# A change to a kernel

A Trainium2 kernel in raw Bass. Each change is traced through the code before it is run; then its result is given, and at the end why.

## The inputs

From the reference program:

~~~python
D_MODEL = 1024
BATCH = 1
SEQ = 256
DEPTH = 1
N_HEADS_ATTN = 8
HEAD_DIM = 64
D_ATTN = N_HEADS_ATTN * HEAD_DIM
Q_BLOCK = 128
D_SSM = D_MODEL // 2
SSM_GROUP = 16
N_SSM_GROUPS = D_SSM // SSM_GROUP
SSM_STATE = 64
DT_MIN = 1e-3
DT_MAX = 1e-1
N_EXPERT_GROUPS = 4
EXPERTS_PER_GROUP = 8
N_EXPERTS = N_EXPERT_GROUPS * EXPERTS_PER_GROUP
TOP_K = 2
D_EXPERT = D_MODEL // 4
D_IN_PROJ = 3 * D_ATTN + N_HEADS_ATTN + D_SSM + 2 * D_MODEL
EPS = 1e-6
NEG_INF = -1e30
DEPTH_2 = 2
N_MIXERS = 2
MEM_LEN = 256
MEM_HEADS = 4
MEM_WIDTH = MEM_HEADS * HEAD_DIM
MIX_WIDTH = D_MODEL - MEM_WIDTH
CONV_WIDTH = 31
MOBA_HEADS = MIX_WIDTH // HEAD_DIM
MOBA_BLOCK = 256
MOBA_TOPK = 3
Q_CHUNK = 64
N_GROUPS = 4
EXPERT_TOPK = 2
D_EXPERT_2 = 512
LN_EPS = 1e-5
DEEPNORM_ALPHA = (2 * DEPTH_2) ** 0.25
DEEPNORM_BETA = (8 * DEPTH_2) ** -0.25
N_CONV_LAYERS = (DEPTH_2 + 1) // 2
N_MOBA_LAYERS = DEPTH_2 // 2
_drawn_inputs = setup_inputs
def setup_inputs(seed=0):
    out = dict(first_inputs(seed))
    for name, value in second_inputs(seed + 1).items():
        if name != "x":
            out[name + "_2"] = value
    return out
def setup_inputs(seed=0):
    import zlib
    import numpy as np
    out = dict(_drawn_inputs(seed))
    spreads = {}
    factors = {'norm_mix_g': 3.116,
     'q_norm_g': 8.0,
     'k_norm_g': 5.363,
     'ssm_A_re': 64.0,
     'ssm_B_re': 3.074,
     'ssm_C_re': 2.871,
     'b_router_group': 12.714,
     'b_router_expert': 14.719,
     'conv_dw_b_2': 5.36,
     'conv_ln_g_2': 74.06,
     'conv_ln_b_2': 71.112,
     'b_rg_2': 7.703,
     'b_re_2': 21.683,
     'norm_ffn_g': 3.304}
    for name, (base, spread) in spreads.items():
        noise = np.random.default_rng([zlib.crc32(name.encode()), seed]).standard_normal(out[name].shape)
        drawn = base * np.exp(spread * noise) if base else spread * noise
        out[name] = __import__('jax').numpy.asarray(drawn.astype(out[name].dtype))
    for name, factor in factors.items():
        out[name] = (out[name] * factor).astype(out[name].dtype)
    return out
~~~

## The kernel

This version passes the check below. Parts that the changes do not touch are left out, as marked.

~~~python
from contextlib import ExitStack
import numpy as np
import concourse.bass as bass
from concourse import mybir
ALU = mybir.AluOpType
ACT = mybir.ActivationFunctionType
AX = mybir.AxisListType
F32 = mybir.dt.float32
I32 = mybir.dt.int32
P = 128
D = 1024
KD = D // P
T = 256
TH = T // P
HD = 64
NE, NG, EPG = 32, 4, 8
NR = NG + NE
TOP_K = 2
GROUP = {"e1": 4, "e2": 2, "e3": 2}
CAPS = {e: P // x for e, x in GROUP.items()}
STEPS = {e: NE // x for e, x in GROUP.items()}
# ... lines 22 to 25 left out
BLOCK = 32
NJ = 16
NQ = 4
HALF_T = 128
LEVELS = 7
SIGMOID_AT = 8
SHARED = 5
KEYS_AT, VALUES_AT = 2, 3
TAPS = 31
# ... lines 35 to 42 stand in the diff
NBUF1 = 4
ALPHA = (2 * 2) ** 0.25
MASKED = -1e30
TWO_PI_HI = 6.28125
TWO_PI_LO = 2 * np.pi - 6.28125
ROUND = 1.5 * 2 ** 23
SIN_MAX = 3.1415925
VEC = {}
_n = 0
for _name, _w in (("mix_g", KD), ("qg", 1), ("kg", 1), ("a_re", NJ), ("a_im", NJ), ("log_dt", NJ),
                  ("d_skip", NQ), ("dw_b", MT), ("ln_g", MT), ("ln_b", MT), ("dw_w", MT * TAPS),
# ... lines 54 to 56 left out
NVEC = _n
# ... lines 58 to 62 left out
FIRST_LOADS = {"e1": (0, 1, 2, 3, 4, 5, 6, 7, 8, 9, 10, 11), "e2": (3, 4, 5, 0, 2, 1), "e3": (1, 2, 3, 4, 0, 5)}
# ... lines 64 to 67 left out
def _build(ctx, nc, ins, out):
    def sb(name, shape, dt=F32):
        return ctx.enter_context(nc.sbuf_tensor(name, shape, dt))
    sems = {}
    def flag(name):
        if name not in sems:
            sems[name] = ctx.enter_context(nc.semaphore(name))
        return sems[name]
    ring = sb("ring", [P, NSLOT, SLOT])
    ring_flat = ring[:, :, :].rearrange("p s n -> p (s n)")
    x_sb = sb("x_sb", [P, TH, D])
    xT = sb("xT", [P, KD, T])
    ident = sb("ident", [P, P])
    ones_row = sb("ones", [P, 2 * P])
    ones = ones_row[:, 0:P]
    before = sb("before", [P, P])
    mask = sb("mask", [P, TH, T])
    no_sum = sb("no_sum", [P, 512], mybir.dt.bfloat16)
    col_id = sb("col_id", [P, NIDS])
    vec = sb("vec", [P, NVEC])
    rows = sb("rows", [P, 2, D])
    head_sel = rows[:, 0, :].rearrange("p (h t) -> p h t", h=8)
    nF = sb("nF", [P, T])
    mem_k = sb("mem_k", [P, 2, T])
    mem_v = sb("mem_v", [P, TH, 256])
    wr = sb("wr", [P, KD, NR])
    brow = sb("brow", [P, 8 + 3 * NR])
    small = sb("small", [P, 256])
    ovf = sb("ovf", [P, 2 * NOVF + 2], I32)
    split = sb("split", [P, NE // 2], I32)
    slot_id = sb("slot_id", [P, 2, P])
    group_in = sb("group_in", [P, TH, NG])
    expert_in = sb("expert_in", [P, TH, NE])
    arena = sb("arena", [P, 15360])
    def at(off, *dims):
        n = int(np.prod(dims))
        a = arena[:, off:off + n]
        if len(dims) == 1:
            return a
        names = "abcd"[:len(dims)]
        return a.rearrange(f"p ({' '.join(names)}) -> p {' '.join(names)}",
                           **{c: d for c, d in zip(names[:-1], dims[:-1])})
    V = lambda name: vec[:, VEC[name][0]:VEC[name][1]]
# ... lines 111 to 115 left out
    mixedT = at(4096, KD, T)
# ... lines 117 to 125 left out
    b_rows = ring[:, 4, 0:1024].rearrange("p (c q s) -> p c q s", c=2, q=NQ)
    c_cols = ring[:, 4, 1024:2048].rearrange("p (c j n) -> p c j n", c=2, j=NJ)
    P_buf = rows[:, :, :].rearrange("p a (b t) -> p (a b) t", b=4)
    PT_buf = sb("PT_buf", [P, 2, T])
    gatez = at(0, MT, T)
    hpad = at(2048, MT, PAD + T)
    conv = at(3840, MT, T)
    sq = at(5376, MT, T)
# ... lines 134 to 140 stand in the diff
    qz3m = at(6144, 4, T)
    xh = at(0, TH, D)
    S = at(2048, 2, TH, P)
    Sw = at(2560, 2, TH, P)
    SwT = at(3072, T)
    xg = at(3328, 2, KD, P)
    sg = at(5376, 512)
    hT = at(5888, 4, P)
# ... lines 149 to 158 left out
    w_memv = at(10880, KD, 256)
    gain = rows[:, 0, :]
    mem_tok = at(9216, TH, D)
    memT = at(13312, KD, T)
    wf = sb("wf", [P, KD, 8])
    e_tab = sb("e_tab", [P, LEVELS + 1, 2, NJ])
    ssm_s = sb("ssm_s", [P, 16, NJ])
# ... lines 166 to 201 left out
    psum = ctx.enter_context(nc.psum_tensor("psum", [P, 8, 512], F32))
    bank_full = [flag(f"bank_full{b}") for b in range(8)]
    bank_free = [flag(f"bank_free{b}") for b in range(8)]
    plan, uses = {}, [0] * 8
    def use(name, bank):
        plan[name] = (bank, uses[bank])
# ... lines 208 to 255 left out
        use((name + "rank",), 7)
    plan_moe("e1")
    before_moe = {"e1": list(uses)}
    use(("memk",), 5)
    use(("memv",), 6)
    plan_turn("x2T", 4)
    use(("qm2",), 4)
# ... lines 263 to 269 stand in the diff
    for n in range(4):
        use(("res2", n), 2 + n)
    plan_moe("e2")
    before_moe["e2"] = list(uses)
    plan_turn("x3T", 4)
    use2("qm3")
    for th in range(TH):
# ... lines 277 to 289 left out
    def open_bank(pe, *name):
        b, m = plan[name]
        if m:
            pe.wait_ge(bank_free[b], m)
        return b
    def close_bank(ins, *name):
        ins.then_inc(bank_full[plan[name][0]], 1)
    def full(eng, *name):
        b, m = plan[name]
        eng.wait_ge(bank_full[b], m + 1)
        return psum[:, b, :]
    def read_out(ins, *name):
        ins.then_inc(bank_free[plan[name][0]], 1)
    def evacuated(eng, *name):
        b, m = plan[name]
# ... lines 305 to 311 left out
    for n in range(3):
        last_use[f"c{n}"] = ("conv", 2 * n + 1)
# ... lines 314 to 318 left out
    for part, (names, width) in enumerate(zip(STREAM, (3, NSLOT, NSLOT))):
        for n, c in enumerate(names):
            s = PLACES[part][n % width]
# ... lines 322 to 331 left out
    def load_chunk(sp, c):
        s, _, prior = where[c]
# ... lines 334 to 340 left out
    def chunk(pe, c, inner):
        s, before_, _ = where[c]
        pe.wait_ge(loaded[2 * s], 16 * (before_ + 1))
        return ring[:, s, :].rearrange("p (k n) -> p k n", n=inner)
    def moe_slots(e, u):
        if e == "e1":
            return [(hs, 2, u) for hs in (6, 7, 8, 9, 10, 11, 0, 1, 4, 5, 2, 3)]
        return [(2 * w, 2, u) for w in range(6)]
# ... lines 349 to 355 stand in the diff
        "vec": ["x_ms", "h_tok", "ssm_adt", "ssm_angle", "ssm_powers2", "powers_im5", "powers_im6", "ssm_state0",
                "ssm_state1", "qk_ms", "f_abs", "qk_tok", "logf"] + [f"ssm_state{n}" for n in range(2, 2 * NQ)] + ["y_ssm", "x1_0", "x1_1", "x1_ms0", "e1_tok0", "x1_2", "x1_3", "x1_ms1", "e1_tok1a", "e1_tok"] + moe_steps("e1")
        + ["x2_0", "x2"] + [f"glu_in{n}" for n in range(MT)] + ["conv_done", "conv_off0", "conv_off2", "conv_off4", "conv_var"]
        + normed("ln21", "e2") + moe_steps("e2") + ["ln22_var0", "ln22_var1", "x3_0", "x3"] + normed("ln31", "e3") + moe_steps("e3")
        + ["ln32_var0", "ln32_var1", "x_final0", "x_final"],
# ... lines 361 to 367 stand in the diff
        assert milestones[who][said[who]] == name, (name, milestones[who][said[who]])
        said[who] += 1
        eng.sem_inc(finished[who], 1)
    def after(eng, who, name):
        eng.wait_ge(finished[who], milestones[who].index(name) + 1)
    per_step = {"S": 2, "gathA": 1, "gathB": 1, "xgA": 1, "xgB": 1, "silu": 1, "h": 1, "T": 1, "hT": 1, "Sw": 1, "SwT": 1,
                "down": 1, "outA": 1, "outB": 1, "scattered": 1}
    ahead = ("S", "gathA", "gathB", "xgA", "xgB")
    def before_layer(e, name):
        return sum(per_step[name] * (STEPS[x] + (name in ahead)) for x in GROUP if x < e)
    SEED = 1
    def moe_wait(eng, e, name, value):
        eng.wait_ge(flag("moe_" + name), value + (before_layer(e, name) + SEED))
    heads_before = {"at1": 0, "at2": 8, "at3m": 12, "at3": 16}
# ... lines 382 to 389 left out
    def _(sp):
        sp.dma_start(x_sb[:, :, :], ins["x"].rearrange("(h p) d -> p h d", p=P)).then_inc(flag("x_loaded"), 16)
        sp.dma_start(vec[:, :], ins["vec"]).then_inc(small_sem, 16)
# ... lines 393 to 395 left out
        for jj in range(4):
            r = slice(32 * jj, 32 * jj + 32)
            for c_ in range(2):
                own = ins["b_blk"][c_].rearrange("p (q j) s -> p q j s", q=NQ)[r, :, jj, :]
                sp.dma_start(b_rows[r, c_, :, :], own).then_inc(flag("b_loaded"), 16)
# ... lines 401 to 403 left out
        for part, e in enumerate(("e1", "e2", "e3")):
            if part == 0:
                full(sp, "y", NQ - 1)
            base = moe_used[e]
            X = GROUP[e]
            last = STEPS[e] // 2 - 1
            def load_group(u, step, i):
                for w, (hs, per, at_u) in enumerate(moe_slots(e, u)):
                    sp.wait_ge(used[hs], i * per + (base[hs] + at_u + SEED))
# ... lines 413 to 427 left out
            with sp.If(n > 0):
                with sp.Fori(0, n) as k:
                    for w, (hs, per, _) in enumerate(moe_slots(e, 0)):
                        expert = sp.value_load(ovf[0:1, bass.ds(k * X + (NOVF + w % X), 1)], min_val=0, max_val=NE - 1)
                        sp.wait_ge(used[hs], moe_used[e][hs] + STEPS[e] // 2 * per + SEED)
# ... lines 433 to 439 left out
        for th, name in enumerate(("x_final0", "x_final")):
            after(sp, "vec", name)
# ... lines 442 to 444 left out
    def _(po):
        made = flag("pool_made")
        n = [0]
        def step(ins_):
            n[0] += 1
            ins_.then_inc(made, 1)
            po.wait_ge(made, n[0])
        step(po.memset(ident[:, :], 0.0))
        step(po.affine_select(out=ident[:, :], in_=ident[:, :], compare_op=ALU.not_equal, fill=1.0, base=0,
                              pattern=[[-1, P]], channel_multiplier=1))
        finish(po, "pool", "ident")
        step(po.memset(no_sum[:, :], 0.0))
        finish(po, "pool", "no_sum")
        step(po.memset(ones_row[:, :], 1.0))
        step(po.memset(before[:, :], 1.0))
        step(po.affine_select(out=before[:, :], in_=before[:, :], compare_op=ALU.is_gt, fill=0.0, base=0,
                              pattern=[[1, P]], channel_multiplier=-1))
        step(po.memset(mask[:, :, :], 0.0))
        for h in range(TH):
            step(po.affine_select(out=mask[:, h, :], in_=mask[:, h, :], compare_op=ALU.is_ge, fill=MASKED,
                                  base=P * h, pattern=[[-1, T]], channel_multiplier=1))
        step(po.iota(col_id[:, :], pattern=[[1, NIDS]], base=0, channel_multiplier=0,
                     allow_small_or_imprecise_dtypes=True))
        for c0, first, width in ((0, 2 * BLOCK, BLOCK), (BLOCK, 3 * BLOCK, BLOCK), (2 * BLOCK, 0, 2 * BLOCK)):
            for x in range(2):
                step(po.iota(slot_id[:, x, c0:c0 + width], pattern=[[(1, -1)[x], width]], base=(first, P - 1 - first)[x],
                             channel_multiplier=0, allow_small_or_imprecise_dtypes=True))
        for a in (group_in, expert_in):
            step(po.memset(a[:, :, :], 1.0))
            step(po.memset(a[:, :, 0:1], 0.0))
        step(po.memset(rows[:, 0, :], 1.0))
        step(po.affine_select(out=head_sel, in_=head_sel, compare_op=ALU.is_equal, fill=0.0, base=0,
# ... lines 477 to 482 stand in the diff
        after(po, "vec", "ssm_powers2")
        pw = powers
        step(po.memset(pw[:, 0, :, 0:1], 1.0))
        step(po.memset(pw[:, 1, :, 0:1], 0.0))
        scratch = at(6144, 2, NJ * HALF_T // 2)
        for k in range(LEVELS):
            Lk = 1 << k
            er = e_pow(k, 0).unsqueeze(2).broadcast_to([P, NJ, Lk])
            ei = e_pow(k, 1).unsqueeze(2).broadcast_to([P, NJ, Lk])
# ... lines 492 to 494 left out
            if k > SHARED:
                after(po, "vec", f"powers_im{k - 1}")
            step(po.tensor_tensor(t1, pr, er, ALU.mult))
            step(po.tensor_tensor(t2, pi, ei, ALU.mult))
            step(po.tensor_tensor(pw[:, 0, :, Lk:2 * Lk], t1, t2, ALU.subtract))
            if k < SHARED:
                step(po.tensor_tensor(t1, pr, ei, ALU.mult))
                step(po.tensor_tensor(t2, pi, er, ALU.mult))
# ... lines 503 to 508 stand in the diff
        for name in per_step:
            pe.sem_inc(flag("moe_" + name), SEED)
        for s in used:
            pe.sem_inc(s, SEED)
        for e in ("e1", "e2", "e3"):
            pe.sem_inc(flag(e + "_ovf_pe"), OVF_PE)
        def turn_to_T(name, src, ready=None, which=range(4)):
            for n in which:
                th, kk = n // 2, n % 2
                if ready and ready[n]:
                    after(pe, "vec", ready[n])
                b = open_bank(pe, name, n)
                for k in range(4):
                    last = pe.transpose(psum[:, b, k * P:(k + 1) * P], src[:, th, (4 * kk + k) * P:(4 * kk + k + 1) * P], ident[:, :])
                close_bank(last, name, n)
# ... lines 524 to 526 left out
        def to_T(w, cols, name, rhs, K=KD):
            b = open_bank(pe, *name)
            for n, c in enumerate(cols):
                for k in range(K):
                    last = mm(psum[:, b, n * T:(n + 1) * T], w[:, k, c * P:(c + 1) * P], rhs[:, k, :],
                              start=(k == 0), stop=(k == K - 1))
            close_bank(last, *name)
        def to_tok(w, c0, c1, name, th, lhs, k0=0, K=KD, start=True, stop=True, close=True):
            b = open_bank(pe, *name) if start else plan[name][0]
            for k in range(K):
                last = mm(psum[:, b, 0:c1 - c0], lhs[:, k0 + k, th * P:(th + 1) * P], w[:, k, c0:c1],
                          start=(start and k == 0), stop=(stop and k == K - 1))
            if close:
                close_bank(last, *name)
            return last
        def attention(name, heads, qz, kT, v, causal, forget=False, between=iter(())):
            N = 2 * heads
            def unit(n):
                p, th, j = n // 4, n // 2 % 2, n % 2
                return 2 * p + j, th, (P if causal and th == 0 else T)
            nbuf, buf = buffers(name)
            LAG = nbuf - 1
            for n in range(N + LAG + 2):
                if n < N:
                    h, th, W = unit(n)
                    b = open_bank(pe, name, "score", n)
                    last = mm(psum[:, b, 0:W], qz[:, h, th * P:(th + 1) * P], kT(h)[:, 0:W], start=True, stop=not forget)
                    if forget:
                        last = mm(psum[:, b, 0:W], head_sel[:, h, :], nF[:, 0:W], start=False, stop=True)
                    close_bank(last, name, "score", n)
                for _ in range(2):
                    next(between, None)
                m = n - LAG - 2
                if m >= 0:
                    h, th, W = unit(m)
                    p = m // 4
                    evacuated(pe, name, "pt", m)
                    b = open_bank(pe, name, "pv", p) if m % 4 == 0 else plan[(name, "pv", p)][0]
                    for s in range(W // P):
                        last = mm(psum[(h % 2) * HD:(h % 2 + 1) * HD, b, th * P:(th + 1) * P], v(s, h),
                                  PT_buf[:, m % 2, s * P:(s + 1) * P], start=(s == 0), stop=(s == W // P - 1))
                    if m % 4 == 3:
                        close_bank(last, name, "pv", p)
                m = n - LAG
                if 0 <= m < N:
                    h, th, W = unit(m)
                    b = open_bank(pe, name, "pt", m)
                    attn_wait(pe, name, "probs", m + 1)
                    for s in range(W // P):
                        last = pe.transpose(psum[:, b, s * P:(s + 1) * P], P_buf[:, buf(m), s * P:(s + 1) * P], ident[:, :])
                    close_bank(last, name, "pt", m)
            for _ in between:
                pass
        def to_T_steps(w, cols, name, rhs, K=KD, at_once=1):
# ... lines 581 to 603 left out
        def moe(e, tok):
# ... lines 605 to 642 left out
            moe_wait(pe, e, "S", 1)
# ... lines 644 to 656 left out
            def step_(u, i, keys=False, values=False):
# ... lines 658 to 671 left out
                moe_wait(pe, e, "xgA", c(1))
                for g in range(2):
# ... lines 674 to 677 left out
                    if g == 0:
                        moe_wait(pe, e, "hT", c(0))
                    else:
                        moe_wait(pe, e, "SwT", c(0))
# ... lines 682 to 684 left out
                    for k in range(KD):
                        if g == 0 and k == 4:
                            moe_wait(pe, e, "xgB", c(1))
                        for n in blocks:
# ... lines 689 to 696 left out
                            if k == KD - 1 and (e == "e1" or n in (1, 3)):
                                last.then_inc(used[slots[X * g + (n if e == "e1" else n == 1)][0]], 1)
                moe_wait(pe, e, "S", c(4, 2))
                moe_wait(pe, e, "outA", c(0))
                gather(1 - u, 0)
                moe_wait(pe, e, "h", c(1))
# ... lines 703 to 705 left out
                moe_wait(pe, e, "outB", c(0))
# ... lines 707 to 710 left out
                moe_wait(pe, e, "hT", c(1))
# ... lines 712 to 714 left out
                for half in range(2):
                    moe_wait(pe, e, ("xgA", "xgB")[half], c(2))
                    for f in range(F):
                        for n in blocks:
# ... lines 719 to 726 left out
                            if half and f == F - 1 and (e == "e1" or n in (1, 3)):
                                last.then_inc(used[slots[2 * X + (n if e == "e1" else n == 1)][0]], 1)
                    if half == 0:
                        last.then_inc(flag("moe_down"), 1)
                moe_wait(pe, e, "SwT", c(1))
                moe_wait(pe, e, "outA", c(1))
                for half in range(2):
                    if half:
                        moe_wait(pe, e, "outB", c(1))
# ... lines 736 to 746 left out
            moe_wait(pe, e, "xgA", STEPS[e] + 1)
            moe_wait(pe, e, "xgB", STEPS[e] + 1)
# ... lines 749 to 791 left out
            moe_wait(pe, e, "scattered", STEPS[e])
# ... lines 793 to 838 left out
        last = mm(psum[0:8, b, 0:T], brow[0:1, 0:8], ones_row[0:1, :], start=False, stop=True)
# ... lines 840 to 869 left out
        def glu_and_ssm():
            for _ in range(4):
                yield
            pe.wait_ge(flag("gelu"), NQ)
            for n in range(2):
                yield from to_T_steps(chunk(pe, "glu", 512), (2 * n, 2 * n + 1), ("glu", n), yg, 4, 2)
            for _ in range(2 * (SIGMOID_AT + 3) - 12):
                yield
            after(pe, "vec", "y_ssm")
            for n in range(4):
                yield from to_T_steps(chunk(pe, "ps", D), (2 * n, 2 * n + 1), ("ps", n), y_ssm, 4, 2)
# ... lines 881 to 885 left out
        attention("at1", 8, qz1, lambda h: kT1[:, h // 2, :], lambda s, h: v_tok[:, s, h * HD:(h + 1) * HD], True, True,
                  between=glu_and_ssm())
# ... lines 888 to 894 left out
        residual("res1", ("wo0", "wo1"), mixedT, "e1", xh)
        moe("e1", xh)
        turn_to_T("x2T", x_sb, ("x2_0", None, "x2", None))
        wait_T("x2T")
        w = chunk(pe, "c3", 512)
        to_T(w, (0, 1), ("qm2",), xT)
        def conv_in(n):
            w = chunk(pe, f"c{n // 2}", 512)
            to_T(w, (2 * (n % 2), 2 * (n % 2) + 1), ("conv", n), xT)
        for n in range(MT):
            conv_in(n)
# ... lines 906 to 928 stand in the diff
        for k in range(MT):
            last = mm(psum[:, b, 0:T], ones[:, :], conv[:, k, :], start=(k == 0), stop=(k == MT - 1))
        close_bank(last, "mean")
        b = open_bank(pe, "var")
        for k in range(MT):
            if k % 2 == 0:
                pe.wait_ge(flag("conv_sq"), k // 2 + 1)
            last = mm(psum[:, b, 0:T], ones[:, :], sq[:, k, :], start=(k == 0), stop=(k == MT - 1))
        close_bank(last, "var")
        for p in range(2):
            evacuated(pe, "at2", "pv", p)
        w = [chunk(pe, c, D) for c in ("w2o0", "w2o1")]
        for ks in (range(MT, KD), range(MT)):
            for n in range(4):
# ... lines 943 to 945 left out
                b = open_bank(pe, "res2", n) if ks[0] else plan[("res2", n)][0]
                for k in ks:
                    if ks[0] == 0 and n == 0:
                        pe.wait_ge(flag("conv_out"), k + 1)
                    last = mm(psum[:, b, :], yT[:, k, th * P:(th + 1) * P], w[k // 4][:, k % 4, hf * 512:(hf + 1) * 512],
                              start=(k == MT), stop=(k == MT - 1))
                if ks[0] == 0:
                    close_bank(last, "res2", n)
# ... lines 954 to 963 left out
        def more_projections():
            yield from to_T_steps(chunk(pe, "m0", 512), (2, 3), ("mq", 1), xT)
            yield from to_T_steps(chunk(pe, "m1", 512), (0, 1), ("mq", 2), xT)
        attention("at3m", 4, qz3m, lambda h: mem_k[:, h // 2, :], lambda s, h: mem_v[:, s, h * HD:(h + 1) * HD], False,
                  between=more_projections())
# ... lines 969 to 1006 left out
        attention("at3", 12, qz3, lambda h: kT3[:, h // 2, :], lambda s, h: v3[:, s, h * HD:(h + 1) * HD], True,
                  between=first_outputs())
# ... lines 1009 to 1015 left out
    def _(ac):
        act = ac.activation
        chain = flag("act_chain")
        n_chain = [0]
        def step(ins_):
            n_chain[0] += 1
            ins_.then_inc(chain, 1)
            ac.wait_ge(chain, n_chain[0])
        def copy_out(name, dst, src):
            read_out(act(dst, src, ACT.Copy), *name)
        def attention(name, heads, out_T, hooks={}):
            N = 2 * heads
            def width(n):
                return P if name in ("at1", "at3") and n // 2 % 2 == 0 else T
            nbuf, buf = buffers(name)
            LAG = nbuf - 1
            for n in range(N + LAG + 2):
                if n in hooks:
                    hooks[n]()
                if n < N:
                    W = width(n)
                    attn_wait(ac, name, "logits", n + 1)
                    act(P_buf[:, buf(n), 0:W], P_buf[:, buf(n), 0:W], ACT.Exp, bias=nmax[:, buf(n):buf(n) + 1],
                        accum_out=psums[:, buf(n):buf(n) + 1]).then_inc(flag("attn_exp"), 1)
                m = n - LAG
                if 0 <= m < N:
                    W = width(m)
                    src = full(ac, name, "pt", m)
                    copy_out((name, "pt", m), PT_buf[:, m % 2, 0:W], src[:, 0:W])
                m = n - LAG - 2
                if m >= 0 and m % 4 == 3:
                    p = m // 4
                    src = full(ac, name, "pv", p)
                    copy_out((name, "pv", p), out_T[:, p, :], src[:, 0:T])
        def moe(e):
# ... lines 1051 to 1053 left out
            def gathered(par):
                act(xg[:, par, 0:4, :], psum[:, 4, :].rearrange("p (k c) -> p k c", k=4), ACT.Copy).then_inc(flag("moe_xgA"), 1)
# ... lines 1056 to 1067 left out
            moe_wait(ac, e, "gathA", 1)
            gathered(0)
            def step_(u, i):
# ... lines 1071 to 1075 left out
                moe_wait(ac, e, "gathA", c(2))
                gathered(1 - u)
                moe_wait(ac, e, "T", c(1))
                act(hT[:, 0:F, :], psum[:, 5, 0:FW].rearrange("p (f c) -> p f c", f=F), ACT.Copy).then_inc(flag("moe_hT"), 1)
                moe_wait(ac, e, "down", c(1))
                act(og[:, 0:512], psum[:, 4, :], ACT.Copy).then_inc(flag("moe_outA"), 1)
# ... lines 1082 to 1104 left out
        def take_T(name, which=(1, 3)):
# ... lines 1106 to 1130 left out
        step(act(f_e, f_abs, ACT.Exp, scale=-1.0))
        step(act(f_l, f_e, ACT.Ln, bias=1.0))
# ... lines 1133 to 1136 left out
        after(ac, "pool", "zeros")
        for th in range(TH):
            src = full(ac, "qT", th).rearrange("p (j t) -> p j t", j=4)
            d = qz1[:, :, th * P:(th + 1) * P].rearrange("p (j o) t -> p j o t", o=2)
            for o in range(2):
                r = slice(o * HD, (o + 1) * HD)
                last = act(d[r, :, o, :], src[r], ACT.Copy, scale=q_gain[r])
                if o == 0:
                    step(last)
            read_out(last, "qT", th)
        for th in range(TH):
            src = full(ac, "kT", th).rearrange("p (j t) -> p j t", j=4)
            copy = act(kT1[:, :, th * P:(th + 1) * P], src, ACT.Copy, scale=V("kg"))
            read_out(copy, "kT", th)
        src = full(ac, "F")
        copy_out(("F",), Ft, src[:, 0:16].rearrange("p (a h) -> p a h", a=2))
        def take_gate(n):
            src = full(ac, "gate", n)
            read_out(act(gates[:, 2 * n:2 * n + 2, :], src.rearrange("p (a t) -> p a t", a=2), ACT.Sigmoid), "gate", n)
# ... lines 1156 to 1160 left out
        def glu_gates():
            for n in range(2):
                src = full(ac, "glu", n)
                read_out(act(y_ssm[:, 2 * n:2 * n + 2, :], src.rearrange("p (a t) -> p a t", a=2), ACT.Sigmoid), "glu", n)
        attention("at1", 8, ya, {SIGMOID_AT: glu_gates})
        ac.dma_start(gain, ins["rows"][0:1, :].partition_broadcast(P)).then_inc(flag("gain_loaded"), 16)
        ac.dma_start(mem_tok, ins["mem"].rearrange("(h p) d -> p h d", p=P)).then_inc(flag("mem_loaded"), 16)
        for th in range(TH):
            for hf in range(2):
                n = 2 * th + hf
                after(ac, "vec", f"x1_{n}")
                step(act(junk[:, 0:512], x_sb[:, th, hf * 512:(hf + 1) * 512], ACT.Square, accum_out=half_ms[:, n:n + 1]))
            finish(ac, "act", f"x1_sq{th}")
            after(ac, "vec", f"x1_ms{th}")
            step(act(rms_r[:, th:th + 1], rms_r[:, th:th + 1], ACT.Sqrt, scale=1.0 / D))
            finish(ac, "act", f"x1_rms{th}")
            take_T("e1xT", (2 * th + 1,))
        moe("e1")
        def load_rows(a):
# ... lines 1180 to 1207 stand in the diff
        after(ac, "vec", "conv_var")
        step(act(stat[:, 1, :], stat[:, 1, :], ACT.Sqrt))
        finish(ac, "act", "conv_std")
        for n in range(MT):
            ac.wait_ge(flag("conv_norm"), n + 1)
            act(yT[:, n, :], conv[:, n, :], ACT.Silu, bias=V("ln_b")[:, n:n + 1], scale=V("ln_g")[:, n:n + 1]).then_inc(flag("conv_out"), 1)
        def layer_norm(name, e=None):
            for th in range(TH):
                after(ac, "vec", name + f"_var{th}")
                step(act(ln_r[:, th:th + 1], ln_r[:, th:th + 1], ACT.Sqrt))
                finish(ac, "act", name + f"_std{th}")
# ... lines 1219 to 1221 left out
        after(ac, "vec", "e2_tok")
# ... lines 1223 to 1229 left out
        attention("at3m", 4, yT[:, MT:KD, :])
# ... lines 1231 to 1236 left out
        attention("at3", 12, yT[:, 0:MT, :])
        load_rows(5)
        layer_norm("ln31", "e3")
        after(ac, "vec", "e3_tok")
# ... lines 1241 to 1244 left out
    def _(ve):
        chain = flag("vec_chain")
        n_chain = [0]
        tt, ts, stt = ve.tensor_tensor, ve.tensor_scalar, ve.scalar_tensor_tensor
        def step(ins_):
            n_chain[0] += 1
            ins_.then_inc(chain, 1)
            ve.wait_ge(chain, n_chain[0])
        def counted(ins_):
            n_chain[0] += 1
            ins_.then_inc(chain, 1)
            return n_chain[0]
        def tell(name):
            finish(ve, "vec", name)
# ... lines 1259 to 1264 left out
        def take_T(name, scale=None, which=range(4)):
# ... lines 1266 to 1275 left out
        def split_heads(name, dst, src, j0, s1, s2=None):
# ... lines 1277 to 1285 left out
        def attention(name, heads, op, scalar, causal, hooks={}):
            N = 2 * heads
            def unit(n):
                p, th, j = n // 4, n // 2 % 2, n % 2
                return 2 * p + j, th, (P if causal and th == 0 else T)
            nbuf, buf = buffers(name)
            for n in range(N + 2):
                if n in hooks:
                    hooks[n]()
                if n < N:
                    h, th, W = unit(n)
                    src = full(ve, name, "score", n)[:, 0:W]
                    if n >= nbuf:
                        full(ve, name, "pt", n - nbuf)
                    dst = P_buf[:, buf(n), 0:W]
                    if causal:
                        ins_ = stt(out=dst, in0=src, scalar=scalar(h, th), in1=mask[:, th, 0:W], op0=op, op1=ALU.add)
                    else:
                        ins_ = ts(dst, src, scalar(h, th), None, op)
                    read_out(ins_, name, "score", n)
                m = n - 2
                if m >= 0:
                    attn_wait(ve, name, "exp", m + 1)
                    inverted = counted(ve.reciprocal(precip[:, buf(m):buf(m) + 1], psums[:, buf(m):buf(m) + 1]))
                if n < N:
                    evacuated(ve, name, "score", n)
                    ve.tensor_reduce(nmax[:, buf(n):buf(n) + 1], dst, AX.X, ALU.max, negate=True).then_inc(flag("attn_logits"), 1)
                if m >= 0:
                    Wm = unit(m)[2]
                    ve.wait_ge(chain, inverted)
                    ts(P_buf[:, buf(m), 0:Wm], P_buf[:, buf(m), 0:Wm], precip[:, buf(m):buf(m) + 1], None, ALU.mult).then_inc(flag("attn_probs"), 1)
# ... lines 1317 to 1339 left out
        def residual_norm(name, ln, a, e):
            ve.wait_ge(flag(f"rows{a}"), 32)
# ... lines 1342 to 1381 left out
        def moe_sum(e, alpha, normed):
            moe_wait(ve, e, "scattered", STEPS[e])
# ... lines 1384 to 1393 left out
        def layer_norm(name, a, results):
            ve.wait_ge(flag(f"rows{a}"), 32)
# ... lines 1396 to 1400 left out
        def split_pairs():
# ... lines 1402 to 1408 left out
            ve.wait_ge(chain, n)
            step(ve.tensor_copy(split[:, :], r_choice))
        def moe(e):
# ... lines 1412 to 1452 left out
            own = rank[:, :, 0:NE]
# ... lines 1454 to 1458 left out
            def places(par, j):
                if e == "e1":
                    s4 = S[:, par, :, :].rearrange("p h (x c) -> p h x c", x=X)
                    ids = col_id[:, 0:CAP].unsqueeze(1).unsqueeze(1).broadcast_to([P, TH, X, CAP])
                    tt(s4, ids, over(rank[:, :, bass.ds(j * X, X)], P, TH, X, CAP), ALU.is_equal).then_inc(flag("moe_S"), 1)
                else:
                    made = flag(e + "_hits")
                    ids = slot_id[:, :, :].unsqueeze(1).broadcast_to([P, TH, 2, P])
                    tt(hits, ids, over(slot[:, :, bass.ds(j * 2, 2)], P, TH, 2, P), ALU.is_equal).then_inc(made, 1)
                    ve.wait_ge(made, j * 2 + 1)
                    tt(S[:, par, :, :], hits[:, :, 0, :], hits[:, :, 1, :], ALU.add).then_inc(flag("moe_S"), 1)
            def shares_of(par, j):
                if e == "e1":
                    s4, sw4 = (a[:, par, :, :].rearrange("p h (x c) -> p h x c", x=X) for a in (S, Sw))
                    moe_wait(ve, e, "S", j * 2 + 1)
                    tt(sw4, s4, over(wcomb[:, :, bass.ds(j * X, X)], P, TH, X, CAP), ALU.mult).then_inc(flag("moe_S"), 1)
                else:
                    made = flag(e + "_hits")
                    tt(shares, hits, over(wcomb[:, :, bass.ds(j * 2, 2)], P, TH, 2, P), ALU.mult).then_inc(made, 1)
# ... lines 1478 to 1494 left out
            moe_wait(ve, e, "gathB", 1)
            gathered(0)
            def step_(u, n, i):
# ... lines 1498 to 1501 left out
                moe_wait(ve, e, "silu", n + 1)
                tt(hh[:, 0:FW], sg[:, 0:FW], psum[:, 6, 0:FW], ALU.mult).then_inc(flag("moe_h"), 1)
                moe_wait(ve, e, "gathB", n + 2)
                gathered(1 - u)
                moe_wait(ve, e, "Sw", n + 1)
# ... lines 1507 to 1522 left out
            step(ts(r_extra, r_extra, float(CAP), None, ALU.mult))
# ... lines 1524 to 1527 left out
            step(stt(out=first_slot, in0=col_id[:, 0:I], scalar=float(CAP), in1=first_slot, op0=ALU.mult, op1=ALU.subtract))
            step(ts(first_slot, first_slot, r_caps[:, 0:1], -float(T), ALU.add, ALU.add))
            step(tt(there, r_pos[:, NE - 1:NE].broadcast_to([P, I]), col_id[:, 0:I], ALU.is_gt))
            step(tt(first_slot, first_slot, there, ALU.mult))
            step(ts(first_slot, first_slot, float(T), None, ALU.add))
            step(tt(expert, expert, there, ALU.mult))
            first = there.rearrange("p (a b) -> p a b", b=X)[:, :, 0]
            step(ve.tensor_reduce(r_list[:, 2 * NOVF:2 * NOVF + 1], first, AX.X, ALU.add))
            if I < NOVF:
                for n0 in (0, NOVF):
                    step(ve.memset(r_list[:, n0 + I:n0 + NOVF], 0.0))
# ... lines 1539 to 1544 stand in the diff
                        read_out(ve.tensor_copy(mem_v[:, :, :], src.rearrange("p (a t) -> p a t", a=2)), "memv")
                    step_(n % 2, n, n // 2)
            else:
                with ve.Fori(0, last) as i:
                    step_(1, i * 2 + 1, i)
                    step_(0, i * 2 + 2, i + 1)
                step_(1, STEPS[e] - 1, last)
            ovp, ovv = flag(e + "_ovf_pe"), flag(e + "_ovf_vec")
            n = ve.value_load(ovf[0:1, 2 * NOVF:2 * NOVF + 1], min_val=0, max_val=ITEMS[e] // X)
            with ve.If(n > 0):
                moe_wait(ve, e, "scattered", STEPS[e])
                with ve.Fori(0, n) as k_:
                    ve.wait_ge(ovp, k_ * OVF_PE + OVF_PE)
                    for x in range(X):
                        item = ve.value_load(ovf[0:1, bass.ds(k_ * X + x, 1)], min_val=0, max_val=T)
                        expert = ve.value_load(ovf[0:1, bass.ds(k_ * X + (NOVF + x), 1)], min_val=0, max_val=NE - 1)
                        s3, sw3 = (a[:, 0, :, x * CAP:(x + 1) * CAP] for a in (S, Sw))
                        rank_x, w_x = (a[:, :, bass.ds(expert, 1)].broadcast_to([P, TH, CAP]) for a in (rank, wcomb))
                        tt(s3, rows_over(col_id[:, bass.ds(item, CAP)], TH), rank_x, ALU.is_equal).then_inc(ovv, 1)
# ... lines 1564 to 1578 left out
        step(ts(rms_r, rms_ms, 1.0 / D, 1e-6, ALU.mult, ALU.add))
        tell("x_ms")
        after(ve, "act", "x_rms")
        step(ve.reciprocal(rms_r, rms_r))
        for th in range(TH):
            step(ts(h_tok[:, th, :], x_sb[:, th, :], rms_r[:, th:th + 1], None, ALU.mult))
        tell("h_tok")
# ... lines 1586 to 1592 left out
        step(stt(out=sc(7), in0=sc(6), scalar=-TWO_PI_HI, in1=s_th, op0=ALU.mult, op1=ALU.add))
        step(stt(out=sc(7), in0=sc(6), scalar=-TWO_PI_LO, in1=sc(7), op0=ALU.mult, op1=ALU.add))
        step(ts(sc(5), sc(7), SIN_MAX, -SIN_MAX, ALU.min, ALU.max))
        step(stt(out=sc(6), in0=sc(5), scalar=-1.0, in1=sc(5), op0=ALU.mult, op1=ALU.min))
# ... lines 1597 to 1600 left out
        for k in range(LEVELS):
# ... lines 1602 to 1604 left out
            ve.wait_ge(chain, n)
# ... lines 1606 to 1627 left out
        for c_ in range(2):
# ... lines 1629 to 1636 left out
            ve.wait_ge(chain, n)
# ... lines 1638 to 1648 left out
        def ssm_states(q):
# ... lines 1650 to 1655 left out
            for half in range(2):
# ... lines 1657 to 1659 left out
                n0 = counted(tt(zs[:, 0, :, :], s_t, b_in[:, 1, :, :], ALU.mult))
# ... lines 1661 to 1663 left out
                ve.wait_ge(chain, n0)
                counted(tt(w_[:, 0, :, :], tmp[:, 0, :, :], zs[:, 0, :, :], ALU.add))
                ve.wait_ge(chain, n1)
# ... lines 1667 to 1675 left out
                ve.wait_ge(chain, n)
                counted(tt(tmp, c_both, zs, ALU.mult))
                n0 = counted(tt(w_[:, 0, :, :], s_t, zs[:, 1, :, :], ALU.mult))
                n1 = counted(tt(w_[:, 1, :, :], s_t, zs[:, 0, :, :], ALU.mult))
                ve.wait_ge(chain, n0)
                counted(tt(w_[:, 0, :, :], tmp[:, 0, :, :], w_[:, 0, :, :], ALU.subtract))
                ve.wait_ge(chain, n1)
# ... lines 1683 to 1706 left out
        src = full(ve, "f")
        read_out(ve.tensor_copy(f_raw, src[0:8, 0:T]), "f")
        evacuated(ve, "f")
        step(stt(out=f_abs, in0=f_raw, scalar=-1.0, in1=f_raw, op0=ALU.mult, op1=ALU.max))
# ... lines 1711 to 1718 left out
        step(stt(out=f_log, in0=f_raw, scalar=0.0, in1=f_l, op0=ALU.min, op1=ALU.subtract))
# ... lines 1720 to 1731 left out
        def ssm_gated():
# ... lines 1733 to 1735 left out
            tell("y_ssm")
        def take_ps(n):
            src = full(ve, "ps", n).rearrange("p (a t) -> p a t", a=2)
            read_out(tt(mixedT[:, 2 * n:2 * n + 2, :], src, gates[:, 8 + 2 * n:10 + 2 * n, :], ALU.mult), "ps", n)
# ... lines 1740 to 1744 left out
        attention("at1", 8, ALU.add, lambda h, th: Ft[:, th, h:h + 1], True, hooks)
        for n in range(2, 4):
            take_ps(n)
        for n in range(4):
            src = full(ve, "pa", n).rearrange("p (a t) -> p a t", a=2)
            read_out(tt(mix_tmp, src, gates[:, 2 * n:2 * n + 2, :], ALU.mult), "pa", n)
# ... lines 1751 to 1756 left out
        moe("e1")
        moe_sum("e1", 1.0, None)
        take_T("x2T")
        ve.memset(hpad[:, :, 0:PAD], 0.0)
        step(ve.memset(qz2, 0.0))
        src = full(ve, "qm2").rearrange("p (a t) -> p a t", a=2)
        split_heads(("qm2",), qz2, src, 0, None)
        tap = flag("conv_tap")
        dw = V("dw_w")
        def glu_in(n):
            after(ve, "act", f"conv_gate{n}")
            src = full(ve, "conv", n)
# ... lines 1769 to 1792 stand in the diff
        read_out(ts(stat[:, 0, :], src[:, 0:T], 1.0 / MIX, None, ALU.mult), "mean")
        evacuated(ve, "mean")
        for n in range(0, MT, 2):
            step(tt(conv[:, n:n + 2, :], conv[:, n:n + 2, :], rows_over(stat[:, 0, :], 2), ALU.subtract))
            tell(f"conv_off{n}")
        src = full(ve, "var")
        read_out(ts(stat[:, 1, :], src[:, 0:T], 1.0 / MIX, 1e-5, ALU.mult, ALU.add), "var")
        evacuated(ve, "var")
        tell("conv_var")
        after(ve, "act", "conv_std")
        step(ve.reciprocal(stat[:, 1, :], stat[:, 1, :]))
        for n in range(MT):
            tt(conv[:, n, :], conv[:, n, :], stat[:, 1, :], ALU.mult).then_inc(flag("conv_norm"), 1)
# ... lines 1806 to 1811 left out
        src = full(ve, "qm3").rearrange("p (a t) -> p a t", a=2)
# ... lines 1813 to 1818 left out
        attention("at3m", 4, ALU.mult, lambda h, th: HD ** -0.5, False)
        take_queries(1)
        take_queries(2)
        attention("at3", 12, ALU.mult, lambda h, th: HD ** -0.5, True)
# ... lines 1823 to 1826 left out
def _tiles(w, c0, c1, slot=True):
    w = w[:, c0:c1]
    k = w.shape[0] // P
    w = w.reshape(k, P, c1 - c0).transpose(1, 0, 2)
    if k * (c1 - c0) < SLOT:
        out = np.zeros((P, SLOT), np.float32)
        if k == KD:
            out.reshape(P, KD, 512)[:, :, :c1 - c0] = w
# ... lines 1835 to 1841 left out
def _layout(a):
# ... lines 1843 to 1853 left out
    for n in range(3):
        cols = [cw[:, c + P * (2 * n + m):c + P * (2 * n + m + 1)] for m in range(2) for c in (0, MIX)]
# ... lines 1856 to 1886 left out
    rows = [a["norm_ffn_g"][0]]
# ... lines 1888 to 1907 left out
~~~

## The check

Each version is built for the chip and then run in the instruction-level simulator with its race detector on. The run must end, and the outputs must be finite and agree with the reference within bounds. A version can fail by a data race, a semaphore race, a deadlock, NaN or inf, wrong values, a read of memory that it has not written, or a refusal by the build. The simulator fills memory that was never written with NaN and refuses most reads of bytes that still belong to an earlier tile. The race detector takes semaphore waits and drains, with what follows from them, as order. Queue order serves between TensorE's matmuls and transposes, except in the row-tile case below; on another engine it does not order a compute instruction's write after an earlier compute instruction's read, whatever the distance. It also counts as data races, when nothing orders them, two engines on one PSUM bank and 32-partition quadrant, reads included; two matmuls from different row tiles of one tiling mode into one bank and quadrant; and two Pool instructions in which different Q7 cores both read or both write the same 16 partitions, the cores being counted from each operand's start partition. A wait on an engine's compute instruction covers its earlier compute instructions. Most reads of SBUF or PSUM bytes last written under another tensor's name are refused, padding included.

## Change 1, to the kernel above

~~~diff
--- before.py
+++ after.py
@@ -35,8 +35,10 @@
 MIX = 768
 MT = MIX // P
 PAD = TAPS - 1
-TAP_STEP = 6
-VEC_TILES = 4
+VEC_TILES = 2
+STACK = 4
+WINDOWS = (TAPS + STACK) // STACK
+SPAN = T + STACK * (WINDOWS - 1)
 SLOT = 4096
 NSLOT = 6
 NBUF = 6
@@ -134,7 +136,13 @@
     stat = at(6912, 4, T)
     qz2 = at(8192, 4, T)
     yT = at(9216, KD, T)
-    diag = at(11264, TAPS, P)
+    tap_w = at(11264, MT - VEC_TILES, STACK, WINDOWS, BLOCK)
+    tap_id = sb("tap_id", [P, BLOCK])
+    tap_col = sb("tap_col", [P, MT - VEC_TILES, STACK, WINDOWS])
+    spans = [at(5376, 9, SPAN), at(9216, 5, SPAN), at(1536, 1, SPAN), rows[:, 1, 512:512 + SPAN].rearrange("p (a n) -> p a n", a=1)]
+    span_at = [a[:, n, :] for a in spans for n in range(a.shape[1])]
+    def stacked(n, m):
+        return span_at[(n - VEC_TILES) * STACK + m]
     qz3 = at(0, 12, T)
     kT3 = at(3072, MT, T)
     v3 = at(4608, TH, MIX)
@@ -263,7 +271,7 @@
     for n in range(MT):
         use(("conv", n), (0, 1, 2, 3, 6, 7)[n])
     plan_attention("at2", 4)
-    for n in range(VEC_TILES, MT):
+    for n in range(VEC_TILES, MT, 2):
         use2("depthwise", n)
     use2("mean")
     use2("var")
@@ -349,7 +357,7 @@
     def moe_view(e, hs):
         return ring[:, hs // 2, (hs % 2) * 2048:(hs % 2) * 2048 + (2 if e == "e1" else 4) * 1024]
     def moe_steps(e):
-        return [e + n for n in ("_sel", "_gd", "_d21", "_split", "_items")]
+        return [e + n for n in ("_sel", "_gd", "_d21", "_split", "_items") + (("_tap_col",) if e == "e1" else ())]
     def normed(ln, e):
         return [ln + "_var0", e + "_tok0", ln + "_var1", e + "_tok1a", e + "_tok"]
     milestones = {
@@ -361,7 +369,7 @@
         "act": ["x_sq", "x_rms", "ssm_dt", "ssm_mag", "ssm_sin", "qk_rms", "f_ln", "x1_sq0", "x1_rms0", "x1_sq1", "x1_rms1", "e1_ge", "e1_p2"]
         + [f"conv_gate{n}" for n in range(MT)] + ["conv_std", "ln21_std0", "ln21_std1", "e2_ge", "e2_p2", "ln22_std0", "ln22_std1",
                                                   "ln31_std0", "ln31_std1", "e3_ge", "e3_p2", "ln32_std0", "ln32_std1"],
-        "pool": ["ident", "no_sum", "masks", "zeros", "powers_low", "powers_re5", "powers_re6"]}
+        "pool": ["ident", "no_sum", "masks", "tap_id", "zeros", "powers_low", "powers_re5", "powers_re6", "tap_w", "spans"]}
     finished = {who: flag(who + "_finished") for who in milestones}
     said = {who: 0 for who in milestones}
     def finish(eng, who, name):
@@ -477,6 +485,11 @@
                               pattern=[[-1, 8], [0, P]], channel_multiplier=1))
         step(po.memset(nF[:, :], 0.0))
         finish(po, "pool", "masks")
+        step(po.memset(tap_id[:, :], 0.0))
+        for g in range(STACK):
+            step(po.affine_select(out=tap_id[:, :], in_=tap_id[:, :], compare_op=ALU.not_equal, fill=1.0, base=-g * BLOCK,
+                                  pattern=[[-1, BLOCK]], channel_multiplier=1))
+        finish(po, "pool", "tap_id")
         step(po.memset(ring[:, 4, 1024:2048], 0.0))
         step(po.memset(qz1, 0.0))
         finish(po, "pool", "zeros")
@@ -503,6 +516,19 @@
                 step(po.tensor_tensor(pw[:, 1, :, Lk:2 * Lk], t1, t2, ALU.add))
             if k >= SHARED - 1:
                 finish(po, "pool", "powers_low" if k < SHARED else f"powers_re{k}")
+        after(po, "vec", "e1_tap_col")
+        full(po, "memv")
+        for tile in range(MT - VEC_TILES):
+            step(po.tensor_tensor(tap_w[:, tile, :, :, :].rearrange("p m k c -> p (m k) c"),
+                                  tap_id[:, :].unsqueeze(1).broadcast_to([P, STACK * WINDOWS, BLOCK]),
+                                  tap_col[:, tile, :, :].rearrange("p m k -> p (m k)").unsqueeze(2).broadcast_to([P, STACK * WINDOWS, BLOCK]),
+                                  ALU.mult))
+        finish(po, "pool", "tap_w")
+        moe_wait(po, "e1", "scattered", STEPS["e1"])
+        for a in spans:
+            for cols in (slice(0, PAD), slice(SPAN - STACK, SPAN)):
+                step(po.memset(a[:, :, cols], 0.0))
+        finish(po, "pool", "spans")
     @block.tensor
     def _(pe):
         mm = pe.matmul
@@ -906,23 +932,21 @@
         evacuated(pe, "qm2")
         evacuated(pe, "memk")
         evacuated(pe, "memv")
-        def depthwise(n):
-            after(pe, "vec", f"glu_in{n}")
-            b = open_bank(pe, "depthwise", n)
-            for k in range(TAPS):
-                pe.wait_ge(flag("diag_made"), (n - VEC_TILES) * TAPS + k + 1)
-                last = mm(psum[:, b, 0:T], diag[:, k, :], hpad[:, n, k:k + T], start=(k == 0), stop=(k == TAPS - 1))
-                if k == TAPS - 1:
-                    close_bank(last, "depthwise", n)
-                elif n < MT - 1:
-                    last.then_inc(flag("diag_used"), 1)
-                yield
+        def depthwise():
+            after(pe, "pool", "tap_w")
+            for n in range(VEC_TILES, MT):
+                pe.wait_ge(flag("stacked"), (n - VEC_TILES + 1) * STACK * STACK)
+                b = plan[("depthwise", n - 1)][0] if n % 2 else open_bank(pe, "depthwise", n)
+                for k in range(WINDOWS):
+                    for m in range(STACK):
+                        last = mm(psum[m * BLOCK:(m + 1) * BLOCK, b, n % 2 * T:(n % 2 + 1) * T], tap_w[:, n - VEC_TILES, m, k, :],
+                                  stacked(n, m)[:, k * STACK:k * STACK + T], start=(k == 0), stop=(k == WINDOWS - 1))
+                    if n % 2 and k == WINDOWS - 1:
+                        close_bank(last, "depthwise", n - 1)
+                    yield
         attention("at2", 4, qz2, lambda h: mem_k[:, h // 2, :], lambda s, h: mem_v[:, s, h * HD:(h + 1) * HD], False,
-                  between=depthwise(VEC_TILES))
-        for n in range(VEC_TILES + 1, MT):
-            for _ in depthwise(n):
-                pass
-        for n in range(VEC_TILES, MT):
+                  between=depthwise())
+        for n in range(VEC_TILES, MT, 2):
             evacuated(pe, "depthwise", n)
         after(pe, "vec", "conv_done")
         b = open_bank(pe, "mean")
@@ -1180,28 +1204,30 @@
             for r in range(2):
                 ac.dma_start(rows[:, r, :], ins["rows"][a + r:a + r + 1, :].partition_broadcast(P)).then_inc(flag(f"rows{a}"), 16)
         take_T("x2T")
-        def make_diag(n, k):
-            w = V("dw_w")[:, n * TAPS + k:n * TAPS + k + 1]
-            act(diag[:, k, :], ident[:, :], ACT.Copy, scale=w).then_inc(flag("diag_made"), 1)
-        for k in range(TAPS):
-            make_diag(VEC_TILES, k)
-        for n in range(MT):
+        def stack_taps(n, which):
+            after(ac, "vec", f"glu_in{n}")
+            for m in which:
+                for g in range(STACK):
+                    width = min(T, SPAN - PAD + g)
+                    act(stacked(n, m)[g * BLOCK:(g + 1) * BLOCK, PAD - g:PAD - g + width],
+                        hpad[m * BLOCK:(m + 1) * BLOCK, n, PAD:PAD + width], ACT.Copy).then_inc(flag("stacked"), 1)
+        def conv_gate(n):
             full(ac, "conv", n)
             step(act(gatez[:, n, :], psum[:, plan[("conv", n)][0], T:2 * T], ACT.Sigmoid))
             finish(ac, "act", f"conv_gate{n}")
-        attention("at2", 4, yT[:, MT:KD, :])
+        for n in range(VEC_TILES + 1):
+            conv_gate(n)
+        after(ac, "pool", "spans")
+        for n in range(VEC_TILES, MT - 1):
+            conv_gate(n + 1)
+            stack_taps(n, range(STACK))
+        attention("at2", 4, yT[:, MT:KD, :], {2 * m: lambda m=m: stack_taps(MT - 1, (m,)) for m in range(STACK)})
+        for n in range(VEC_TILES, MT, 2):
+            src = full(ac, "depthwise", n)
+            for x in range(2):
+                last = act(conv[:, n + x, :], src[:, x * T:(x + 1) * T], ACT.Identity, bias=V("dw_b")[:, n + x:n + x + 1])
+            read_out(last, "depthwise", n)
         load_rows(1)
-        for n in range(VEC_TILES, MT):
-            if n > VEC_TILES:
-                for k in range(TAPS):
-                    if k < TAPS - 1:
-                        ac.wait_ge(flag("diag_used"), (n - VEC_TILES - 1) * (TAPS - 1) + k + 1)
-                    else:
-                        full(ac, "depthwise", n - 1)
-                    make_diag(n, k)
-        for n in range(VEC_TILES, MT):
-            src = full(ac, "depthwise", n)
-            read_out(act(conv[:, n, :], src[:, 0:T], ACT.Identity, bias=V("dw_b")[:, n:n + 1]), "depthwise", n)
         for n in range(0, MT, 2):
             after(ac, "vec", f"conv_off{n}")
             act(sq[:, n:n + 2, :], conv[:, n:n + 2, :], ACT.Square).then_inc(flag("conv_sq"), 1)
@@ -1539,6 +1565,14 @@
             step(ve.tensor_copy(ovf[:, 0:2 * NOVF + 1], r_list[:, 0:2 * NOVF + 1]))
             tell(e + "_items")
             if e == "e1":
+                taps = V("dw_w").rearrange("p (n k) -> p n k", n=MT)
+                step(ve.memset(tap_col[:, :, :, :], 0.0))
+                for g in range(STACK):
+                    for m in range(STACK):
+                        own = taps[m * BLOCK:(m + 1) * BLOCK, VEC_TILES:MT, g:TAPS:STACK]
+                        last_ = counted(ve.tensor_copy(tap_col[g * BLOCK:(g + 1) * BLOCK, :, m, 0:own.shape[2]], own))
+                ve.wait_ge(chain, last_)
+                tell("e1_tap_col")
                 for n in range(1, STEPS[e]):
                     if n == VALUES_AT:
                         src = full(ve, "memv")
@@ -1769,24 +1803,19 @@
             read_out(tt(hpad[:, n, PAD:PAD + T], src[:, 0:T], gatez[:, n, :], ALU.mult), "conv", n)
             evacuated(ve, "conv", n)
             tell(f"glu_in{n}")
-        def depthwise(n0):
-            taps_before = n0 * TAPS
-            for n in (n0, n0 + 1):
-                ts(conv[:, n, :], hpad[:, n, 0:T], dw[:, n * TAPS:n * TAPS + 1], V("dw_b")[:, n:n + 1], ALU.mult, ALU.add).then_inc(tap, 1)
-            with ve.Fori(0, PAD // TAP_STEP) as i:
-                for d in range(TAP_STEP):
-                    for n in (n0, n0 + 1):
-                        ve.wait_ge(tap, i * (2 * TAP_STEP) + (taps_before + 2 * d + n - n0 + 1))
-                        stt(out=conv[:, n, :], in0=hpad[:, n, bass.ds(i * TAP_STEP + (d + 1), T)],
-                            scalar=dw[:, bass.ds(i * TAP_STEP + (d + 1 + n * TAPS), 1)],
-                            in1=conv[:, n, :], op0=ALU.mult, op1=ALU.add).then_inc(tap, 1)
-        glu_in(0)
-        glu_in(1)
-        depthwise(0)
-        for n in range(2, MT):
+        for n in range(VEC_TILES):
             glu_in(n)
+        for k in range(TAPS):
+            if k % 7 == 0 and k:
+                glu_in(VEC_TILES + k // 7 - 1)
+            for n in range(VEC_TILES):
+                w = dw[:, n * TAPS + k:n * TAPS + k + 1]
+                if k:
+                    ve.wait_ge(tap, VEC_TILES * (k - 1) + n + 1)
+                    stt(out=conv[:, n, :], in0=hpad[:, n, k:k + T], scalar=w, in1=conv[:, n, :], op0=ALU.mult, op1=ALU.add).then_inc(tap, 1)
+                else:
+                    ts(conv[:, n, :], hpad[:, n, 0:T], w, V("dw_b")[:, n:n + 1], ALU.mult, ALU.add).then_inc(tap, 1)
         attention("at2", 4, ALU.mult, lambda h, th: HD ** -0.5, False)
-        depthwise(2)
         ve.wait_ge(tap, VEC_TILES * TAPS)
         tell("conv_done")
         src = full(ve, "mean")
~~~

### Trace

1. The hunks in order.
   - Constants: `VEC_TILES = 2`, `STACK = 4`, `WINDOWS` = 35//4 = 8, `SPAN` = 256+28 = 284.
   - Layout: `diag` goes. `tap_w` takes arena 11264..15360. `tap_id` and `tap_col` are new. Sixteen spans lie at arena 5376..7932, 9216..10636 and 1536..1820, and in `rows[:, 1, 512:796]`.
   - Plan: `depthwise` entries for n = 2 and 4 instead of 4 and 5.
   - Milestones: `e1_tap_col` (vec), `tap_id`, `tap_w`, `spans` (pool).
   - Pool: builds `tap_id`, `tap_w` and the zero margins.
   - PE: stacked depthwise matmuls on 32-column tiles.
   - ACT: `stack_taps`, gates moved, `load_rows(1)` moved after the depthwise reads.
   - DVE: builds `tap_col`; two conv tiles with an unrolled tap loop.

2. Space. `tap_id` adds 128 bytes and `tap_col` 4·4·8·4 = 512 bytes per partition. The growth is small and no total can be formed. 9+5+1+1 spans give 16 = 4 tiles × 4 blocks, so `span_at` is indexed 0..15. This closes.

3. Does `tap_col` hold the right taps? For g = 0, 1, 2 the slice `g:TAPS:STACK` has 8 entries, and for g = 3 it has 7 (3..27). The destination uses `0:own.shape[2]`, and the missing entry stays 0 from the memset, which is a `step` and so is waited for. The sixteen copies write disjoint (g, m) cells. `ve.wait_ge(chain, last_)` covers them all before `tell("e1_tap_col")`. That name follows `e1_items` in both list and code. This closes.

4. Are `tap_id` and `tap_w` right? The select fills 1 where p − c − 32g = 0, for g = 0..3, each stepped. `tap_w[32g+c]` thus holds w[32m+c, 4k+g] in column c. The Pool operands are all SBUF, shaped [128, 32, 32], with broadcasts on inputs only. `after(po, "vec", "e1_tap_col")` orders the reads of `tap_col`, and PE waits for `tap_w`. This closes.

5. Are the span contents right? ACT writes columns 30−g onward from `hpad` column 30, so span column u in quadrant g holds `hpad` column u+g. Widths are 254, 255, 256, 256, and the ends are 284, 284, 284, 283. Pool zeroes 0..30 and 280..284 first. Column 283 of g = 3 therefore holds 0, with tap 31's weight 0. The largest read is 28+255 = 283. The product is w[4k+g]·hpad[4k+g+t], the same convolution as before. `after(ac, "pool", "spans")` orders margins before data. This closes.

6. PSUM. Each m writes partitions 32m..32m+32 with K = 128, so all matmuls use one row tile and four column tiles; the Trainium skill's TensorE page gives 0/32/64/96 as output starts. n even takes columns 0..256 and n odd 256..512 of the same bank. The odd group's `start` at k = 0 clears bits after the even group has finished, so no partial sum is lost; the PSUM page says data is kept. `close_bank` comes on the last odd matmul and ACT's `read_out` on its second read. Counts stay at two entries. Where `use2` places them is left out.

7. Could PE wait for `stacked` while ACT waits for PE? n = 2, 3, 4 need 16, 32 and 48, issued before ACT's attention. n = 5 needs 64, from hooks 0, 2, 4, 6. Each tile yields eight times and PE takes two per iteration, so that wait is met at iteration 12. ACT's hook 6 needs scores and early `pt` tiles that PE issued long before. DVE runs `glu_in` for tiles 2 to 5 at k = 7, 14, 21, 28, ahead of its attention, and each matching `conv_gate` comes before ACT's `stack_taps` for that tile. No cycle is found.

8. DVE tap loop. The update of tile n at tap k waits for 2(k−1)+n+1, exactly the previous update of that tile. The final wait is 62 = 2·31. `conv` tiles 2..5 come from ACT, and PE's `evacuated` for 2 and 4 precedes the mean, whose bank-full wait orders DVE. This closes.

9. Later aliases. `sq`, `stat` and yT tiles 0..5 overlap spans, but their writes follow the mean or later, after the depthwise reads. yT tiles 6 and 7 begin at 10752, above 10636. `load_rows(1)` overwrites the `rows` span only after `full(ac, "depthwise", 4)`. This closes.

10. Is `tap_w` written over live e1 data? It covers part of `w_memv` (10880..12928) and all of `memT` (13312..15360). `full(po, "memv")` waits for the last matmul reading them. What occupies 12928..13312 is among lines left out; the printed code does not decide it.

11. Are the span margins written over live e1 data? Pool waits only `moe_wait(po, "e1", "scattered", STEPS["e1"])`, value 8 past the seed. It then zeroes columns at 5376 onward, where `sg` (5376..5888) and `hT` (5888..6400) lie. It also zeroes columns at 1536 onward, inside `xh` (0..2048), the token source `moe("e1", xh)` uses. After the eighth regular step those are finished with. Is that the end of the layer?

12. It is not when items overflow. DVE has `with ve.If(n > 0):`, then `moe_wait(ve, e, "scattered", STEPS[e])`, then `with ve.Fori(0, n)`. The overflow loop thus begins only after the very count Pool waits for. It rebuilds `S[:, 0]`, while SP loads expert weights under `sp.If(n > 0)`. Among its signals are `_ovf_pe` and `_ovf_vec`, and `before_layer` gives `scattered` just STEPS increments per layer. An overflow expert must gather tokens from `xh` and form activations again; the exact buffers are in lines left out, and `sg` and `hT` are the declared ones. Pool waits on nothing from that loop, and the loop on nothing from Pool before `conv` work.

13. Does the loop run? e1 has CAP = 128/4 = 32 places per expert; 256 tokens × 2 choices over 32 experts average 16. `b_router_group` and `b_router_expert` are scaled by 12.7 and 14.7, which pushes load onto favoured experts. One expert above 32 is enough, and that seems more likely than not, though the routing itself cannot be computed here.

14. Weighing. Convolution algebra, counts, milestones and bank use close. The unclosed places are the overflow window in steps 11 to 13 and the hidden 384 columns in step 10. The first depends on the drawn routing, but when it runs, Pool's memsets and the overflow accesses are unordered on every schedule, and the detector would name it before any wrong value. The forecast is a data race between Pool's span zeroing and the e1 overflow loop, with a pass still quite possible if no expert exceeds its places.

Verdict before the run: it fails with a data race (chance of passing: 45 in 100).

### Result

The version passed the check. It also gave the right result on a Trainium2 chip.

## Why change 1 passed

A near version failed with a data race:

~~~text
RaceCondition: Single-core race (core 0)
WRITE(rows) without proper synchronization with prior op READ(rows) which is PE instruction #1768, but this WRITE is only synchronized with PE instructions through #1764. The current op is SDMA packets on HWDGE queue of Activation (qActDynamicHW) engines 0,1,2,3,4,5,6,7,8,9,10,11,12,13,14,15 (#6 on engine 0).
Prior Instruction I-3646 :  PE Matmult out=[dt.float32@psum_set+393984:[[4096, 32], [1, 256]]] in=[dt.float32@rows_set+1560:[[2048, 128], [1, 256]], dt.float32@arena_set+15296:[[15360, 128], [1, 32]]] start_tensor_calc=False stop_tensor_calc=False tile_size=(128, 32) tile_position=(0, 96) 
[cut]
~~~

From that version to this one:

~~~diff
--- before.py
+++ after.py
@@ -1223,5 +1223,4 @@
             stack_taps(n, range(STACK))
         attention("at2", 4, yT[:, MT:KD, :], {2 * m: lambda m=m: stack_taps(MT - 1, (m,)) for m in range(STACK)})
-        load_rows(1)
         for n in range(VEC_TILES, MT, 2):
             src = full(ac, "depthwise", n)
@@ -1229,4 +1228,5 @@
                 last = act(conv[:, n + x, :], src[:, x * T:(x + 1) * T], ACT.Identity, bias=V("dw_b")[:, n + x:n + x + 1])
             read_out(last, "depthwise", n)
+        load_rows(1)
         for n in range(0, MT, 2):
             after(ac, "vec", f"conv_off{n}")
~~~

The riskiest reuse is the last span, which lies in `rows[:, 1, 512:512 + SPAN]`, the buffer that `load_rows(1)` overwrites by DMA from the Activation queue. In this version `load_rows(1)` follows the loop with `src = full(ac, "depthwise", n)`. For n = 4 that wait is met only by `close_bank(last, "depthwise", n - 1)`, on tile 5's last matmul (m = 3, k = 7), the final reader of that span; a wait on an engine's compute instruction covers its earlier compute instructions.

In the near version `load_rows(1)` stood directly after ACT's attention, before that wait. The message names the pair: a WRITE of `rows` by the Activation queue's DMA against a PE matmul read, synchronized only through PE #1764 while the read is #1768. The matmul has `tile_position=(0, 96)`, which is m = 3, and `rows_set+1560`. With 512 floats per half-row offset and a 1024-float row, the span starts at float 1536, so +1560 is 24 floats on: k = 6 of 4-column windows. The next window, k = 7, reads it too.

The rule, from the check and the message: a DMA write over bytes that another engine's compute instructions read needs a wait after the last read. Moving one line supplies it.

The trace in hindsight. The verdict went wrong, resting on steps 12 to 14; what step 11 states is true. Step 12 said "An overflow expert must gather tokens from `xh` and form activations again", and step 14 forecast a race on accesses that the printed code does not show, though the pass shows no such race under these inputs; whether the loop ran is not shown. Step 13 called overflow "more likely than not" from an average of 16 against 32 places and two bias factors, which fixes no routing. The printed lines name S, Sw, `rank`, `wcomb`, `col_id`, `ovf` and weight slots for that loop; S, Sw, `col_id`, `ovf` and the slots lie outside the spans, and where `rank` and `wcomb` lie is left out, so the printed code showed no conflict. A claim about unprinted buffers should have stayed open rather than carry the forecast.

Step 9 did visit the deciding place and closed it correctly: `load_rows(1)` only after `full(ac, "depthwise", 4)`. Step 14 should have named it as the riskiest access. Step 7's iteration count holds: the 24 yields of tiles 2 to 4, at two per iteration, put the wait for 64 at iteration 12 counted from 0, as the hooks are, after hook 6.

To carry over. When a change lends part of a buffer to a new reader, find the next DMA into that buffer and check that its issuing engine has first waited on the last read, not merely on an earlier instruction of the reader.
